# A change to a kernel

A Trainium2 kernel in Tile. Each change is traced through the code before it is run; then its result is given, and at the end why.

## The inputs

From the reference program:

~~~python
D_MODEL = 1024
BATCH = 1
SEQ = 512
DEPTH = 1
CHUNK = 64
GMLP_BLOCK = 128
GMLP_WIDTH = D_MODEL
GMLP_GROUPS = 8
GMLP_GROUP_DIM = GMLP_WIDTH // GMLP_GROUPS
MLSTM_HEADS = 4
MLSTM_HEAD_DIM = 256
MLSTM_WIDTH = MLSTM_HEADS * MLSTM_HEAD_DIM
CONV_K = 4
FFN_DIM = 4 * D_MODEL
EPS = 1e-6
OFF_U = 0
OFF_V = OFF_U + GMLP_WIDTH
OFF_Q = OFF_V + GMLP_WIDTH
OFF_K = OFF_Q + MLSTM_WIDTH
OFF_MV = OFF_K + MLSTM_WIDTH
OFF_O = OFF_MV + MLSTM_WIDTH
OFF_I = OFF_O + MLSTM_WIDTH
OFF_F = OFF_I + MLSTM_HEADS
OFF_GA = OFF_F + MLSTM_HEADS
OFF_GB = OFF_GA + D_MODEL
IN_COLS = OFF_GB + D_MODEL
kernel_name = "hybrid_gmlp_mlstm_adaln_block"
_first_inputs = setup_inputs
_narrow_inputs = setup_inputs
~~~

The reference program's inputs, by name, type and shape:

~~~text
x: float32 [1, 512, 1024]
c: float32 [1, 1024]
w_ada: float32 [1, 1024, 6144]
b_ada: float32 [1, 6144]
norm1_g: float32 [1, 1024]
w_in: float32 [1, 1024, 8200]
conv_w: float32 [1, 4, 2048]
conv_b: float32 [1, 2048]
mlstm_gate_b: float32 [1, 2, 4]
gmlp_ln_g: float32 [1, 1024]
gmlp_ln_b: float32 [1, 1024]
gmlp_ws: float32 [1, 8, 128, 128]
gmlp_bs: float32 [1, 8, 128]
mlstm_hn_g: float32 [1, 1024]
w_out: float32 [1, 1024, 1024]
norm2_g: float32 [1, 1024]
w_ff1: float32 [1, 1024, 4096]
w_ff2: float32 [1, 4096, 1024]
final_g: float32 [1024]
~~~

## The kernel

This version passes the check below. Parts that the changes do not touch are left out, as marked.

~~~python
from contextlib import ExitStack
import concourse.bass as bass
import concourse.tile as tile
from concourse import mybir
from concourse.masks import make_identity
from concourse._compat import with_exitstack
F32 = mybir.dt.float32
F32R = mybir.dt.float32r
BF16 = mybir.dt.bfloat16
AF = mybir.ActivationFunctionType
ALU = mybir.AluOpType
MS = {mybir.EngineType.PE, mybir.EngineType.DVE, mybir.EngineType.Activation, mybir.EngineType.Pool}
PSUM = bass.MemoryType.PSUM
P = 128
D = 1024
T = 512
KT = D // P
TB = T // P
H = 4
DH = 256
FF = 4096
EPS = 1e-6
NEG = -1e30
C_U, C_V, C_Q, C_K, C_MV, C_O, C_I, C_F, C_GA, C_GB = (
    0, 1024, 2048, 3072, 4096, 5120, 6144, 6148, 6152, 7176)
V_C = 0
# ... lines 27 to 32 left out
V_CB = 56
V_CW = 72
V_GBS = 136
V_GI = 144
V_GF = 145
NV = 146
ROW_PAD = 480
WSLOT = 1152
WAT = 12
@with_exitstack
def block_kernel(ctx, tc, vecs_d, rows_d, ws_d, x_d, w_ada, w_in, w_out, w_ff1, w_ff2, out_d):
    nc = tc.nc
    act, dve, pool, pe, sp = nc.scalar, nc.vector, nc.gpsimd, nc.tensor, nc.sync
    const = ctx.enter_context(tc.tile_pool(name="const", bufs=1))
    raws = ctx.enter_context(tc.tile_pool(name="raws", bufs=3))
    wpool = ctx.enter_context(tc.tile_pool(name="wpool", bufs=3))
    psum = ctx.enter_context(tc.tile_pool(name="psum", bufs=8, space=PSUM))
    def bank(nm):
        return psum.tile([P, 512], F32, tag="ps", name=nm)
    vecs = const.tile([P, NV], F32, name="vecs")
    ident = const.tile([P, P], F32, name="ident")
    make_identity(nc, ident)
    ones = const.tile([P, P], F32, name="ones")
    pool.memset(ones, 1.0)
    ones_b = const.tile([P, 2], BF16, name="ones_b")
    pool.memset(ones_b, 1.0)
    ones_r = const.tile([P, P], F32R, name="ones_r")
    dve.tensor_copy(out=ones_r, in_=ones)
    mhalf = const.tile([P, TB], F32, name="mhalf")
    pool.memset(mhalf, -0.5)
    def rsq(o, i):
        pool.tensor_scalar(out=o, in0=i, scalar1=EPS, scalar2=None, op0=ALU.add)
        pool.tensor_tensor(out=o, in0=o, in1=mhalf[:, 0:o.shape[-1]], op=ALU.pow)
    hs = const.tile([P, TB, H], F32, name="hs")
    ss2 = const.tile([P, TB], F32, name="ss2")
    rs2 = const.tile([P, TB], F32, name="rs2")
    const.tile([P, ROW_PAD // 4], F32, name="row_pad")
    a2 = const.tile([P, KT], F32, name="a2")
    b2 = const.tile([P, KT], F32, name="b2")
    bg = []
    def wtile(tg, nm, kk, n, at=0):
        slot = wpool.tile([P, WSLOT], F32R, tag=tg, name=nm)
        return slot[:, at:at + kk * n].rearrange("p (k c) -> p k c", k=kk)
    def load_split(src, kk, n, nm):
        raw = raws.tile([P, kk, n], F32, tag="raw", name="raw_" + nm)
        sp.dma_start(out=raw, in_=src.rearrange("(k p) c -> p k c", p=P))
        wh, wl = wtile("wh", "wh_" + nm, kk, n), wtile("wl", "wl_" + nm, kk, n)
        act.copy(out=wh, in_=raw)
        dve.tensor_sub(out=wl, in0=raw, in1=wh.bitcast(F32))
        if bg:
            bg.pop(0)()
        return wh, wl
    class Stream:
        def __init__(self, pieces, ahead):
            self.todo, self.done, self.ahead = list(pieces), [], ahead
        def prefetch(self, n):
            while self.todo and len(self.done) < n:
                self.done.append(load_split(*self.todo.pop(0)))
        def next(self):
            self.prefetch(self.ahead + 1)
            return self.done.pop(0)
    def pieces(w, col, n, nm):
        return [(w[k * P:(k + 2) * P, col:col + n], 2, n, f"{nm}{k}") for k in range(0, KT, 2)]
    def mm3(out, ah, al, bh, bl, start, stop):
        pe.matmul(out, lhsT=ah, rhs=bh, start=start, stop=False)
        pe.matmul(out, lhsT=ah, rhs=bl, start=False, stop=False)
        pe.matmul(out, lhsT=al, rhs=bh, start=False, stop=stop)
    xpool = ctx.enter_context(tc.tile_pool(name="xpool", bufs=1))
    yb = xpool.tile([P, TB, D], F32, name="yb")
    win = ExitStack()
    xnp = win.enter_context(tc.tile_pool(name="xnp", bufs=1))
    xh = [xnp.tile([P, T], F32R, name=f"xh{k}") for k in range(KT)]
    xl = [xnp.tile([P, T], F32R, name=f"xl{k}") for k in range(KT)]
    def block_fm(stream, nf, rh, rl, nm):
        banks = [bank(f"{nm}b{f}") for f in range(nf)]
        for k0 in range(0, KT, 2):
            wh, wl = stream.next()
            for f in range(nf):
                fs = slice(f * P, (f + 1) * P)
                for kk in range(2):
                    k = k0 + kk
                    mm3(banks[f], wh[:, kk, fs], wl[:, kk, fs], rh[k], rl[k], k == 0, k == KT - 1)
        stream.prefetch(stream.ahead)
        return banks
    def block_tm(stream, lh, ll, nm):
        banks = [bank(f"{nm}b{t}") for t in range(TB)]
        for k0 in range(0, KT, 2):
            wh, wl = stream.next()
            for t in range(TB):
                tsl = slice(t * P, (t + 1) * P)
                for kk in range(2):
                    k = k0 + kk
                    mm3(banks[t], lh[k][:, tsl], ll[k][:, tsl], wh[:, kk], wl[:, kk], k == 0, k == KT - 1)
        stream.prefetch(stream.ahead)
        return banks
    gpe = win.enter_context(tc.tile_pool(name="gates", bufs=1))
    li = gpe.tile([H, T], F32, name="li")
    lf = gpe.tile([H, T], F32, name="lf")
    glo = gpe.tile([64, T], F32, name="glo")
    st = ExitStack()
    stp = st.enter_context(tc.tile_pool(name="start", bufs=1, side="right"))
    araw = st.enter_context(tc.tile_pool(name="araw", bufs=8, side="right"))
    xs = [stp.tile([P, T], F32, name=f"xs{k}") for k in range(KT)]
    xt_banks = [bank(f"xt{k}") for k in range(KT - 1)]
    ss = stp.tile([P, TB], F32, name="ss")
    rs = stp.tile([P, TB], F32, name="rs")
    A1 = stp.tile([P, KT], F32, name="A1")
    B1 = stp.tile([P, KT], F32, name="B1")
    wg = stp.tile([P, KT, 8], F32, name="wg")
    wgs = stp.tile([P, KT, P], F32R, name="wgs")
    pool.memset(wgs.bitcast(F32), 0.0)
    CH = [(k, 1) for k in range(KT)]
    NC = len(CH)
    WARM = (9, 2, 4)
    DIRECT = [(4, 5, 6, 7)] + [()] * (NC - 1)
    NA = [1] + [2] * (NC - 1)
    AHEAD = 5
    ada_raw, w_raw, w_hl = {}, {}, {}
    def load_ada(c):
        k0, nk = CH[c]
        n = nk * P
        ada_raw[c] = []
        for kp in range(4):
            raw = araw.tile([P, 2, 2, n], F32, tag="araw", name=f"ar{c}{kp}")
            src = w_ada[kp * 256:(kp + 1) * 256, 0:2 * D].rearrange("(k p) (v c) -> p k v c", p=P, v=2)
            for kk in range(2):
                sp.dma_start(out=raw[:, kk], in_=src[:, kk, :, k0 * P:k0 * P + n])
            ada_raw[c].append(raw)
    def load_w(c, which):
        k0, nk = CH[c]
        col, n = ((C_Q, 512), (C_K, 256))[which]
        raw = stp.tile([P, nk, n], F32, tag="wraw", name=f"raw_s{c}{which}", bufs=5)
        sp.dma_start(out=raw, in_=w_in[k0 * P:(k0 + nk) * P, col:col + n].rearrange("(k p) c -> p k c", p=P))
        w_raw[(c, which)] = raw
    def s_tile(raw, c, which, nm):
        if which == 0:
            return wtile(nm, f"{nm}_s{c}0", *raw.shape[1:])
        return stp.tile(list(raw.shape), F32R, tag=nm + "1", name=f"{nm}_s{c}1", bufs=2)
    def round_w(c, which):
        raw = w_raw[(c, which)]
        wh = s_tile(raw, c, which, "wh")
        act.copy(out=wh, in_=raw)
        w_hl[(c, which)] = [wh]
    def sub_w(c, which):
        raw, wh = w_raw[(c, which)], w_hl[(c, which)][0]
        wl = s_tile(raw, c, which, "wl")
        dve.tensor_sub(out=wl, in0=raw, in1=wh.bitcast(F32))
        w_hl[(c, which)].append(wl)
    accs = {}
    def ada_rows(c, ks_):
# ... lines 183 to 185 left out
        if c not in accs:
            accs[c] = [stp.tile([P, 2, n], F32, tag=f"acc{q}", name=f"acc{c}{q}", bufs=2) for q in range(NA[c])]
# ... lines 188 to 195 left out
    cps = {}
    def sums(c, terms, first=True, last=True):
        nk = CH[c][1]
        if first:
            cps[c] = bank(f"cp{c}")
        todo = [(tile_, rhs, vi, f) for tile_, rhs in terms for vi in range(2) for f in range(nk)]
        for q, (tile_, rhs, vi, f) in enumerate(todo):
            o = nk * vi + f
            pe.matmul(cps[c][:, o:o + 1], lhsT=tile_[:, vi, f * P:(f + 1) * P], rhs=rhs, start=first and q == 0,
                      stop=last and q == len(todo) - 1)
    def raw_terms(c, ks_):
        return [(ada_raw[c][k // 2][:, k % 2], c_act[:, k:k + 1]) for k in ks_]
    def acc_terms(c):
        return [(acc, ones[:, 0:1]) for acc in accs[c]]
    def col_sums(c):
        sums(c, raw_terms(c, DIRECT[c]) + acc_terms(c))
    def scale_shift(c):
        k0, nk = CH[c]
        cp = cps[c]
        ks = slice(k0, k0 + nk)
        t1 = stp.tile([P, 2], F32, tag="t1", name=f"t1{c}", bufs=2)
        dve.scalar_tensor_tensor(out=t1[:, 0:nk], in0=cp[:, nk:2 * nk], scalar=1.0,
                                 in1=vecs[:, V_BSC1 + k0:V_BSC1 + k0 + nk], op0=ALU.add, op1=ALU.add)
        dve.tensor_add(out=B1[:, ks], in0=cp[:, 0:nk], in1=vecs[:, V_BSH1 + k0:V_BSH1 + k0 + nk])
        dve.tensor_mul(out=A1[:, ks], in0=t1[:, 0:nk], in1=vecs[:, V_N1 + k0:V_N1 + k0 + nk])
    def modulated(c):
        ks = range(CH[c][0], sum(CH[c]))
        for dst in (xh, xs):
            for k in ks:
                act.activation(dst[k], xt_banks[0] if k == 0 else xs[k], AF.Identity, scale=A1[:, k:k + 1],
                               bias=B1[:, k:k + 1])
    def low_x(k):
        dve.tensor_sub(out=xl[k], in0=xs[k], in1=xh[k].bitcast(F32))
    def mm_w(c, which, passes=range(3)):
        k0, nk = CH[c]
        wh, wl = w_hl[(c, which)]
        banks = qk_banks[4 * which:4 + 2 * which]
        for ps_ in passes:
            wx, xx = ((wh, xh), (wl, xh), (wh, xl))[ps_]
            for kk in range(nk):
                k = k0 + kk
                for f, bk in enumerate(banks):
                    pe.matmul(bk, lhsT=wx[:, kk, f * P:(f + 1) * P], rhs=xx[k], start=k == 0 and ps_ == 0,
                              stop=k == KT - 1 and ps_ == 2)
    def mm_gates(c):
        k0, nk = CH[c]
        for k in range(k0, k0 + nk):
            pe.matmul(g_bank, lhsT=wgs[:, k], rhs=xh[k], start=k == 0, stop=False)
            pe.matmul(g_bank, lhsT=wgs[:, k], rhs=xl[k], start=False, stop=k == KT - 1)
    xts = []
    for t in range(TB):
        xt = stp.tile([P, D], F32, tag="xt", name=f"xt_{t}", bufs=4)
        sp.dma_start(out=xt, in_=x_d[t * P:(t + 1) * P, :])
# ... lines 249 to 254 left out
    sp.dma_start(out=wg, in_=w_in[:, C_I:C_I + 8].rearrange("(k p) c -> p k c", p=P))
# ... lines 256 to 259 left out
    epsc = stp.tile([P, 1], F32, name="epsc")
    pool.memset(epsc, EPS)
    def gate_weights():
        for j in range(2):
            s0, d0, d1 = slice(4 * j, 4 * j + 4), slice(32 * j, 32 * j + 4), slice(64 + 32 * j, 68 + 32 * j)
            dve.tensor_copy(out=wgs[:, :, d0], in_=wg[:, :, s0])
            dve.tensor_sub(out=wgs[:, :, d1], in0=wg[:, :, s0], in1=wgs[:, :, d0].bitcast(F32))
    def transpose_x(t, k):
        pe.transpose(out=xt_banks[k][:, t * P:(t + 1) * P], in_=xts[t][:, k * P:(k + 1) * P], identity=ident)
    c_act = const.tile([P, KT], F32, name="c_act")
    with tc.manual_schedule(engines=MS):
        def warm(out, n):
            for _ in range(n):
                pe.matmul(out, lhsT=wgs[:, 0], rhs=wgs[:, 0:4].rearrange("p k c -> p (k c)")[:, 0:out.shape[-1]],
                          start=True, stop=True)
        warm(xt_banks[6], WARM[0])
        act.activation(c_act[:, 0:1], epsc, AF.Silu)
        for t in range(TB):
            sq = stp.tile([P, D], F32, tag="sq", name=f"sq_{t}", bufs=2)
# ... lines 279 to 297 left out
        act.copy(out=xs[2], in_=xt_banks[2])
# ... lines 299 to 309 left out
        act.copy(out=xs[3], in_=xt_banks[3])
# ... lines 311 to 314 left out
        act.copy(out=xs[4], in_=xt_banks[4])
        round_w(1, 0)
        act.copy(out=xs[5], in_=xt_banks[5])
        act.copy(out=xs[6], in_=xt_banks[6])
        round_w(1, 1)
        act.copy(out=xs[7], in_=xt_banks[7])
# ... lines 321 to 325 left out
        def rows_to(c, n):
            if c < NC:
                ada_rows(c, range(done[c], n))
                done[c] = n
# ... lines 330 to 356 left out
    ap_ = att.enter_context(tc.tile_pool(name="attn", bufs=1))
    gp = att.enter_context(tc.tile_pool(name="gatep", bufs=1, side="right"))
    qT, kT = [None] * 8, [None] * 8
    sel = gp.tile([32 + H, H, P], F32R, name="sel")
    mxr = gp.tile([32 + H, T], F32R, name="mxr")
# ... lines 362 to 365 left out
    for col, nm in ((C_GB, "gb0"), (C_O + 512, "o1"), (C_GB + 512, "gb1"), (C_V, "v0"),
                    (C_V + 512, "v1"), (C_U, "u0"), (C_U + 512, "u1"), (C_GA, "ga0"), (C_GA + 512, "ga1")):
        plan += pieces(w_in, col, 512, nm)
    NWO = 3
# ... lines 370 to 372 left out
    def evac_qk(ps_, dst, f, ch, nm, acc=None):
        if acc is None:
            acc = ap_.tile([P, T], F32, tag="cv", name="cv" + nm, bufs=3)
# ... lines 376 to 382 left out
        h_ = ap_.tile([P, T], F32R, tag=nm[0] + "h", name=nm + "h", bufs=5)
        l_ = ap_.tile([P, T], F32R, tag=nm[0] + "l", name=nm + "l", bufs=5)
        act.copy(out=h_, in_=acc)
        pool.tensor_sub(out=l_, in0=acc, in1=h_.bitcast(F32))
        dst[f] = (h_, l_)
    def gates_out():
        act.copy(out=glo, in_=g_bank[64:128, :])
        dve.scalar_tensor_tensor(out=li, in0=g_bank[0:4, :], scalar=vecs[0:4, V_GI:V_GI + 1], in1=glo[0:4, :],
                                 op0=ALU.add, op1=ALU.add)
        dve.scalar_tensor_tensor(out=lf, in0=g_bank[32:36, :], scalar=vecs[32:36, V_GF:V_GF + 1], in1=glo[32:36, :],
                                 op0=ALU.add, op1=ALU.add)
    def scratch(q):
        return yb[:, q // 2, (q % 2) * 512:(q % 2 + 1) * 512]
# ... lines 396 to 401 left out
    def weights(h):
        nb = bank(f"nm{h}")
        pe.matmul(nb, lhsT=sel[:, h, :], rhs=mxr, start=True, stop=True)
        w = ap_.tile([P, 10, P], F32, tag="wts", name=f"wts{h}", bufs=2)
        dg = ap_.tile([P, TB, P], F32, tag="cv", name=f"dg{h}", bufs=3)
# ... lines 407 to 419 left out
    def evac_v(banks, pr):
        h_ = ap_.tile([P, TB, 2, 258], F32R, tag="vh", name=f"vh{pr}")
        l_ = ap_.tile([P, TB, 2, 258], F32R, tag="vl", name=f"vl{pr}")
        pool.memset(h_[:, :, :, 256:258].bitcast(F32), 1.0)
        pool.memset(l_[:, :, :, 256:258].bitcast(F32), 0.0)
        for t in range(TB):
            src = banks[t].rearrange("p (h d) -> p h d", h=2)
            act.copy(out=h_[:, t, :, 0:256], in_=src)
            dve.tensor_sub(out=l_[:, t, :, 0:256], in0=src, in1=h_[:, t, :, 0:256].bitcast(F32))
        return h_, l_
    def scores(h):
        w, offs = weights(h)
        phs, pls = [], []
        for j in range(TB):
# ... lines 434 to 440 left out
            pt = ap_.tile([P, T], F32, tag="pt", name=f"pt{h}{j}", bufs=2)
# ... lines 442 to 444 left out
            ph = ap_.tile([P, n_], F32R, tag=f"ph{j}", name=f"ph{h}{j}", bufs=2)
            pl = ap_.tile([P, n_], F32R, tag=f"pl{j}", name=f"pl{h}{j}", bufs=2)
# ... lines 447 to 451 left out
    def attend(h, vh_, vl_, phs, pls, hn):
        hh = h % 2
        den = ap_.tile([P, TB], F32, tag="den", name=f"den{h}", bufs=2)
        stt = ap_.tile([P, TB, 6], F32, tag="bns", name=f"bns{h}", bufs=2)
        mv = ap_.tile([P, TB, 2], F32, tag="mv", name=f"mv{h}", bufs=2)
# ... lines 457 to 468 left out
        t2 = ap_.tile([P, TB], F32, tag="t2", name=f"t2{h}", bufs=2)
# ... lines 470 to 477 left out
    def sig_o(bk, half, t, pl_):
        so = pl_.tile([P, 512], F32, tag="cv" if half else "so", name=f"so{half}{t}", bufs=3 if half else 4)
        act.activation(so, bk, AF.Sigmoid)
        return so
    def evac_o(sos, half):
        for t in range(TB):
            so = sos(t)
            for hh in range(2):
                h = 2 * half + hh
                ysl = yb[:, t, h * DH:(h + 1) * DH]
                dve.scalar_tensor_tensor(out=ysl, in0=ysl, scalar=hs[:, t, h:h + 1],
                                         in1=so[:, hh * DH:(hh + 1) * DH], op0=ALU.mult, op1=ALU.mult)
    def evac_gb(banks, half, pl_):
        for t in range(TB):
            so = pl_.tile([P, 512], F32, tag="cv", name=f"sgb{half}{t}", bufs=3)
            act.activation(so, banks[t], AF.Sigmoid)
            ysl = yb[:, t, half * 512:(half + 1) * 512]
            dve.tensor_mul(out=ysl, in0=ysl, in1=so)
    hn = ap_.tile([P, D], F32, name="hn")
    sp.dma_start(out=hn, in_=rows_d[0].partition_broadcast(P))
# ... lines 498 to 513 left out
    mu = gp.tile([H, TB + 1], F32, name="mu")
# ... lines 515 to 522 left out
    for i in range(1, TB):
        fr = gp.tile([H, i * P], F32, name=f"fr{i}")
# ... lines 525 to 549 left out
    acols = ap_.tile([P, n], F32, name="acols")
    dve.tensor_copy(out=acols, in_=cols_ps[:, 0:n])
    enm = ap_.tile([P, TB, H], F32, name="enm")
    act.activation(enm.rearrange("p i h -> p (i h)"), cols_ps[:, n:n + TB * H], AF.Exp, scale=-1.0)
    causal = ap_.tile([P, P], F32, name="causal")
# ... lines 555 to 581 left out
    g_ = gm.enter_context(tc.tile_pool(name="gmlp", bufs=1))
    rowp = ctx.enter_context(tc.tile_pool(name="rowp", bufs=1, side="right"))
    mhs = ExitStack()
    mp = mhs.enter_context(tc.tile_pool(name="mhp", bufs=1, side="right"))
    ads = ExitStack()
    pp = ads.enter_context(tc.tile_pool(name="adap", bufs=1, side="right"))
    def ada_acc(base, nm):
        acc = pp.tile([P, D], F32, tag="acc", name="acc" + nm, bufs=2)
        def piece(k):
            raw = pp.tile([P, D], F32, tag="araw", name=f"ar{nm}{k}", bufs=3)
            sp.dma_start(out=raw, in_=w_ada[k * P:(k + 1) * P, base:base + D])
            if k == 0:
                dve.tensor_scalar(out=acc, in0=raw, scalar1=c_act[:, 0:1], scalar2=None, op0=ALU.mult)
            else:
                dve.scalar_tensor_tensor(out=acc, in0=raw, scalar=c_act[:, k:k + 1], in1=acc,
                                         op0=ALU.mult, op1=ALU.add)
        bg.extend([(lambda k=k: piece(k)) for k in range(KT)])
        return acc
    def flush():
        while bg:
            bg.pop(0)()
    def ada_row(acc, brow, nm):
        flush()
        row = rowp.tile([P, D], F32, name="row" + nm)
        sp.dma_start(out=row, in_=brow.partition_broadcast(P))
        ah = pp.tile([P, D], F32R, tag="ah", name="ah" + nm)
        act.copy(out=ah, in_=acc)
        al = pp.tile([P, D], F32R, tag="al", name="al" + nm)
        dve.tensor_sub(out=al, in0=acc, in1=ah.bitcast(F32))
        for hf in range(2):
# ... lines 612 to 617 left out
    def col_parts(acc, nm):
        flush()
        parts = []
        for q in range(3):
            b_ = pp.tile([P, D], BF16, name=f"ab{nm}{q}", tag=f"ab{q}", bufs=1)
            act.copy(out=b_, in_=acc)
            if q < 2:
                dve.tensor_sub(out=acc, in0=acc, in1=b_)
            parts.append(b_)
        return parts
    def ada_col(parts, nm):
        pb = bank(f"col{nm}")
        for k in range(KT):
            for q in range(3):
                pe.matmul(pb[:, k:k + 1], lhsT=parts[q][:, k * P:(k + 1) * P], rhs=ones_b[:, 0:1],
                          start=q == 0, stop=q == 2)
        return pb
    vg = [mp.tile([P, D], F32, tag="mv", name=f"vg{t}", bufs=8) for t in range(TB)]
    acc_g1 = ada_acc(2 * D, "g1")
    ug = [g_.tile([P, D], F32, name=f"ug{t}") for t in range(TB)]
    lng = g_.tile([P, D], F32, name="lng")
    lnb = g_.tile([P, D], F32, name="lnb")
    sp.dma_start(out=lng, in_=rows_d[1].partition_broadcast(P))
    sp.dma_start(out=lnb, in_=rows_d[2].partition_broadcast(P))
    ws = g_.tile([P, 8, P], F32, name="ws")
    sp.dma_start(out=ws, in_=ws_d)
    pool.memset(ws[64:128, :, 0:64], 0.0)
    gst = g_.tile([P, TB, 2, 6], F32, name="gst")
    gmv = g_.tile([P, TB, 2], F32, name="gmv")
    grs = g_.tile([P, TB], F32, name="grs")
    for half in range(2):
        cs = slice(half * 512, (half + 1) * 512)
# ... lines 650 to 657 left out
        cs = slice(half * 512, (half + 1) * 512)
# ... lines 659 to 680 left out
    for half in range(2):
        cs = slice(half * 512, (half + 1) * 512)
        b = block_tm(ws_in, xh, xl, f"ga{half}")
        for t in range(TB):
            so = g_.tile([P, 512], F32, tag="sg", name=f"sga{half}{t}", bufs=3)
# ... lines 686 to 688 left out
        for k in range(4 * half, 4 * half + 4):
# ... lines 690 to 692 left out
            hl = mp.tile([P, 2, T], F32R, tag="mv", name=f"mhl{k}", bufs=8)
# ... lines 694 to 699 left out
    LAST = 4
    ff = ExitStack()
    fp = ff.enter_context(tc.tile_pool(name="ffp", bufs=1))
    xr = yb
    for t in range(TB):
        sp.dma_start(out=xr[:, t, :], in_=x_d[t * P:(t + 1) * P, :])
    acc_g2 = ada_acc(5 * D, "g2")
    def pair_banks(nm, pr):
        return [[bank(f"{nm}{t}{hf}") for hf in range(2)] for t in (2 * pr, 2 * pr + 1)]
    def halves(src, nm):
        hl = []
        for q in range(2):
            h_ = fp.tile([P, 512], F32R, tag="hT", name=f"{nm}h{q}", bufs=32)
            l_ = fp.tile([P, 512], F32R, tag="hT", name=f"{nm}l{q}", bufs=32)
            act.copy(out=h_, in_=src[q])
            dve.tensor_sub(out=l_, in0=src[q], in1=h_.bitcast(F32))
            hl.append((h_, l_))
        return hl
    def load_wo(k):
        if k < NWO:
            wh, wl = ws_in.next()
            return [(wh[:, 0, hf * 512:(hf + 1) * 512], wl[:, 0, hf * 512:(hf + 1) * 512]) for hf in range(2)]
        raw = raws.tile([P, D], F32, tag="raw", name=f"raw_wo{k}")
        sp.dma_start(out=raw, in_=w_out[k * P:(k + 1) * P, :])
        if bg:
            bg.pop(0)()
        return halves([raw[:, 0:512], raw[:, 512:1024]], f"wo{k}")
    def mm_wo(t, k, banks):
        for hf in range(2):
            mm3(banks[hf], mh[k][:, blk[t]], ml[k][:, blk[t]], *wo[k][hf], k == 0, k == KT - 1)
# ... lines 730 to 743 left out
    def resid_norm(t, banks):
        for hf in range(2):
            cs = slice(hf * 512, (hf + 1) * 512)
            tmp = fp.tile([P, 512], F32, tag="tmp", name=f"rt{hf}{t}", bufs=2)
            dve.tensor_mul(out=tmp, in0=banks[hf], in1=g1[:, cs])
            dve.tensor_add(out=xr[:, t, cs], in0=xr[:, t, cs], in1=tmp)
        sc = fp.tile([P, D], F32, tag="sc", name=f"sc2{t}", bufs=2)
        act.activation(sc, xr[:, t, :], AF.Square, scale=1.0 / 32.0, accum_out=ss2[:, t:t + 1])
        rsq(rs2[:, t:t + 1], ss2[:, t:t + 1])
        dve.tensor_scalar(out=sc, in0=xr[:, t, :], scalar1=rs2[:, t:t + 1], scalar2=None, op0=ALU.mult)
        return sc
# ... lines 755 to 765 left out
    x2p = x2s.enter_context(tc.tile_pool(name="x2p", bufs=1, side="right"))
    def tr_banks(pr):
        return [bank(f"tr{pr}{q}") for q in range(4)]
    def transpose_n(t, sc, trb):
        for k in range(KT):
            o = (k % 2) * 256 + (t % 2) * P
            pe.transpose(out=trb[k // 2][:, o:o + P], in_=sc[:, k * P:(k + 1) * P], identity=ident)
    def ring(nm, dt=F32, shape=(2, 256)):
        return fp.tile([P] + list(shape), dt, tag="hT", name=nm, bufs=32)
    xn, x2 = {}, {}
    def mod_n(pr, trb):
        for kp in range(4):
            v = xn[pr, kp] = ring(f"xn{pr}{kp}")
            for kk in range(2):
                k = 2 * kp + kk
                act.activation(v[:, kk], trb[kp][:, kk * 256:(kk + 1) * 256], AF.Identity, scale=a2[:, k:k + 1],
                               bias=b2[:, k:k + 1])
            if pr == 1 and kp < 2:
                h_, l_ = ring(f"x2h{pr}{kp}", F32R), ring(f"x2l{pr}{kp}", F32R)
            else:
                h_ = x2p.tile([P, 2, 256], F32R, name=f"x2h{pr}{kp}")
                l_ = x2p.tile([P, 2, 256], F32R, name=f"x2l{pr}{kp}")
            dve.tensor_copy(out=h_, in_=v)
            dve.tensor_sub(out=l_, in0=v, in1=h_.bitcast(F32))
            x2[pr, kp] = (h_, l_)
    def half_op(pr, kh):
        return lambda kt: tuple(v[:, kt % 2] for v in x2[pr, 2 * kh + kt // 2])
# ... lines 793 to 798 left out
    for k0 in range(0, KT, 2):
        raw = raws.tile([P, 2, 512], F32, tag="raw", name=f"raw_f10{k0}")
        sp.dma_start(out=raw, in_=w_ff1[k0 * P:(k0 + 2) * P, 0:512].rearrange("(k p) c -> p k c", p=P))
        f10 += halves([raw[:, 0], raw[:, 1]], f"f10{k0}")
    for k in range(KT):
        mm_wo(3, k, wobB[1])
    scB.append(resid_norm(3, wobB[1]))
    trB = tr_banks(1)
    fb = [[bank(f"f10b{pr}{nh}") for nh in range(2)] for pr in range(2)]
    def block0(pr, k):
        xh_, xl_ = half_op(pr, k // 4)(k % 4)
        for f in range(4):
            fs = slice(f * P, (f + 1) * P)
            o = fb[pr][f // 2][:, (f % 2) * 256:(f % 2 + 1) * 256]
            mm3(o, f10[k][0][:, fs], f10[k][1][:, fs], xh_, xl_, k == 0 and f % 2 == 0, k == KT - 1 and f % 2 == 1)
    hq = {}
    def quad(n, kh, nh):
        pl_, tg, bf = (x2p, "q", 3) if nh else (raws, "raw", 3)
        raw = pl_.tile([P, 4, 256], F32, tag=tg, name=f"B{n}{kh}{nh}", bufs=bf)
        c0 = n * 512 + nh * 256
        sp.dma_start(out=raw, in_=w_ff1[kh * 512:(kh + 1) * 512, c0:c0 + 256].rearrange("(k p) c -> p k c", p=P))
        return raw
    def op_split(src, nm):
        wh, wl = wtile("wh", "wh_" + nm, 4, 256, WAT), wtile("wl", "wl_" + nm, 4, 256, WAT)
        act.copy(out=wh, in_=src)
        dve.tensor_sub(out=wl, in0=src, in1=wh.bitcast(F32))
        return wh, wl
    NB = FF // 512
    quads = {}
    def load_quads(n, kh):
        if n < NB:
            for nh in range(2):
                quads[n, kh, nh] = quad(n, kh, nh)
    def operands():
        for n in range(1, NB):
# ... lines 834 to 838 left out
            t1 = fp.tile([P, 4, 256], F32, tag="sc", name=f"T1{n}", bufs=2)
            dve.tensor_sub(out=t1, in0=b12, in1=b11)
            t2 = fp.tile([P, 4, 256], F32, tag="sc", name=f"T2{n}", bufs=2)
# ... lines 842 to 854 left out
    def prefetch_op(m):
        while len(opq) < m:
            o = next(ops_, None)
            if o is None:
                return
            opq.append(o)
    for k in range(KT):
        block0(0, k)
# ... lines 863 to 869 left out
    def relu2(dst, src):
        act.activation(dst, src, AF.Relu)
        act.activation(dst, dst, AF.Square)
# ... lines 873 to 876 left out
    for kp in range(2):
        a11, a12, a21, a22 = xn[0, kp], xn[0, kp + 2], xn[1, kp], xn[1, kp + 2]
        for nm, op, dst, i0, i1 in (("S1", dve.tensor_add, a22, a21, a22), ("S3", dve.tensor_sub, a21, a11, a21),
                                    ("S2", dve.tensor_sub, a11, a22, a11), ("S4", dve.tensor_sub, a12, a12, a11)):
            op(out=dst, in0=i0, in1=i1)
            hl = mp.tile([P, 2, 2, 256], F32R, tag="mv", name=f"{nm}hl{kp}", bufs=8)
            act.copy(out=hl[:, 0], in_=dst)
            dve.tensor_sub(out=hl[:, 1], in0=dst, in1=hl[:, 0].bitcast(F32))
            sx[nm, kp] = hl
# ... lines 886 to 889 left out
    def sum_op(nm):
        return lambda kt: tuple(sx[nm, kt // 2][:, q, kt % 2] for q in range(2))
    def product(xop, nm):
        prefetch_op(3)
        wh, wl = opq.pop(0)
        bk = bank(nm)
        for kt in range(4):
            xh_, xl_ = xop(kt)
            for f in range(2):
                fs = slice(f * P, (f + 1) * P)
                mm3(bk[:, f * 256:(f + 1) * 256], wh[:, kt, fs], wl[:, kt, fs], xh_, xl_, kt == 0 and f == 0,
                    kt == 3 and f == 1)
        prefetch_op(2)
        return bk.rearrange("p (f t) -> p f t", f=2)
    GROUPS = "WWWWWW"
    def minus_a21(n):
        if GROUPS[n:n + 1] == "W":
            dve.tensor_sub(out=hq[n, 0, 1], in0=hq[n, 0, 0], in1=hq[n, 0, 1])
    minus_a21(0)
    for n in range(1, NB):
# ... lines 910 to 912 left out
        c11, c12, c21, c22 = c[0, 0], c[1, 0], c[0, 1], c[1, 1]
        act.copy(out=c11, in_=product(half_op(0, 0), f"P1{n}"))
        dve.tensor_add(out=c12, in0=c11, in1=product(sum_op("S2"), f"P6{n}"))
        dve.tensor_add(out=c11, in0=c11, in1=product(half_op(0, 1), f"P2{n}"))
# ... lines 917 to 927 left out
    NF = len(GROUPS)
    NK = FF // P
    KF = 4 * NF
    def later(kind, pas):
        return {("W", 0): ("P1", "P2", "P7", "P3"), ("W", 1): ("P5", "P6", "P4"),
                ("S", 0): ("P2", "P3", "P2", "P3"), ("S", 1): ("P4", "E", "P4", "E")}[kind, pas]
    class Feed:
        def __init__(self, cols, order, make, ahead):
            self.todo = [(n, kh, cols[kh]) for n in order for kh in range(2)]
            self.make, self.have = make, []
            for _ in range(ahead):
                self.more()
        def more(self):
            if self.todo:
                n, kh, (jh, nm) = self.todo.pop(0)
                raw = self.make(f"{nm}{n}{len(self.todo)}")
                r0 = n * 512 + kh_rows[nm] * 256
                sp.dma_start(out=raw, in_=w_ff2[r0:r0 + 256, jh * 512:(jh + 1) * 512].rearrange("(k p) c -> p k c", p=P))
                self.have.append(raw)
        def get(self):
            return self.have.pop(0)
    kh_rows = {"F11": 0, "F21": 1, "F12": 0, "F22": 1}
    order = list(range(NF)) * 2
    left = Feed({0: (0, "F11"), 1: (0, "F21")}, order,
                lambda nm: raws.tile([P, 2, 512], F32, tag="raw", name=nm), 3)
    right = Feed({0: (1, "F12"), 1: (1, "F22")}, order,
                 lambda nm: pass_pool[0].tile([P, 2, 512], F32, tag="q2", name=nm, bufs=4), 0)
    pass_pool = []
    count = [0, 0]
    def w_pair(src, feed=None):
        i = count[0]
        count[0] += 1
        if i % 5 < 3:
            wh, wl = wtile("wh", f"wh_g{i}", 2, 512), wtile("wl", f"wl_g{i}", 2, 512)
        else:
            wh, wl = (pass_pool[0].tile([P, 2, 512], F32R, tag="wx" + q, name=f"w{q}_x{i}", bufs=2) for q in "hl")
        act.copy(out=wh, in_=src)
        dve.tensor_sub(out=wl, in0=src, in1=wh.bitcast(F32))
        if feed:
            feed.more()
        return wh, wl
    def hs_tile(q):
        return hsp.tile([P, 2, 256], F32R, tag="hs" + q, name=f"hs{q}{count[1]}", bufs=6)
    def hl(src):
        i = count[1]
        count[1] += 1
        if i < 2:
            both = fp.tile([P, 2, 2, 256], F32R, tag="sc", name=f"hs0{i}", bufs=2)
            h_, l_ = both[:, 0], both[:, 1]
        else:
            h_, l_ = hs_tile("h"), hs_tile("l")
        act.copy(out=h_, in_=src)
        pool.tensor_sub(out=l_, in0=src, in1=h_.bitcast(F32))
        return h_, l_
    def passes():
        for n in range(2):
            for nh in range(2):
                yield hl(hq[n, nh, 0]), w_pair(left.get(), left)
        for pas in range(2):
            for n, kind in enumerate(GROUPS):
                a11, a12, a21, a22 = hq[n, 0, 0], hq[n, 1, 0], hq[n, 0, 1], hq[n, 1, 1]
                if kind == "W" and pas == 0:
                    if n > 1:
                        yield hl(a11), w_pair(left.get(), left)
                        yield hl(a12), w_pair(left.get(), left)
                    b12, b22 = right.get(), right.get()
                    dve.tensor_sub(out=b12, in0=b22, in1=b12)
                    yield hl(a21), w_pair(b12, right)
                    dve.tensor_sub(out=a21, in0=a22, in1=a21)
                    dve.tensor_sub(out=a12, in0=a12, in1=a21)
                    dve.tensor_add(out=a11, in0=a21, in1=a11)
                    yield hl(a12), w_pair(b22, right)
                elif kind == "W":
                    b11, b12 = left.get(), right.get()
                    dve.tensor_sub(out=b12, in0=b12, in1=b11)
                    left.more()
                    yield hl(a11), w_pair(b12)
                    b22 = right.get()
                    dve.tensor_sub(out=b22, in0=b22, in1=b12)
                    right.more()
                    yield hl(a21), w_pair(b22)
                    b21 = left.get()
                    dve.tensor_sub(out=b21, in0=b21, in1=b22)
                    right.more()
                    yield hl(a22), w_pair(b21, left)
                else:
                    for a_ in ((a11, a12), (a21, a22))[pas]:
                        x_ = hl(a_)
                        yield x_, w_pair(left.get(), left)
                        yield x_, w_pair(right.get(), right)
    plan_ = [(0, key) for key in ("P1", "P2") * 2 + ("P7", "P3") * 2]
    plan_ += [(0, key) for kind in GROUPS[2:] for key in later(kind, 0)]
    plan_ += [(1, key) for kind in GROUPS for key in later(kind, 1)]
    gen = passes()
    ready = []
    def prefetch_step(m):
        while len(ready) < m:
            s_ = next(gen, None)
            if s_ is None:
                return
            ready.append(s_)
    prefetch_step(2)
    x2s.close()
    mhs.close()
    hsp = ff.enter_context(tc.tile_pool(name="hsp", bufs=1, side="right"))
    fing = hsp.tile([P, D], F32, name="fing")
    ps_stack = ExitStack()
    pass_pool.append(ps_stack.enter_context(tc.tile_pool(name="passes", bufs=1, side="right")))
    for _ in range(4):
        right.more()
    ws_ff = Stream([(w_ff2[k * P:(k + 1) * P, :], 1, D, f"f2{k}") for k in range(KF, NK - LAST)], 2)
    hsq = {}
    def hs_pair(kp):
        for th in range(2):
            hsq[kp, th] = hl(hq[kp // 2, kp % 2, th])
    acc_b, res = {}, {}
    def rtile(nm, t):
        res[nm, t] = hsp.tile([P, 512], F32, name=f"r{nm}{t}")
        return res[nm, t]
    def gated(nm, t, row, hf):
        cs = slice(hf * 512, (hf + 1) * 512)
        r_ = res[nm, t]
        dve.tensor_mul(out=r_, in0=r_, in1=g2[:, cs])
        dve.tensor_add(out=xr[:, row, cs], in0=xr[:, row, cs], in1=r_)
    def after(key):
        for t in range(2):
            b_ = acc_b.get((key, t))
            if key == "P1":
                act.copy(out=rtile("1", t), in_=b_)
            elif key == "P7":
                dve.tensor_add(out=rtile("7", t), in0=res["1", t], in1=b_)
            elif key == "P3":
                dve.tensor_add(out=rtile("3", t), in0=res["1", t], in1=b_)
            elif key == "P2":
                dve.tensor_add(out=res["1", t], in0=res["1", t], in1=b_)
            elif key == "P5":
                dve.tensor_add(out=res["3", t], in0=res["3", t], in1=b_)
                dve.tensor_add(out=rtile("5", t), in0=res["7", t], in1=b_)
            elif key == "P6":
                for nm in ("3", "7", "5"):
                    dve.tensor_add(out=res[nm, t], in0=res[nm, t], in1=b_)
    last_of = {key: max(i for i, p_ in enumerate(plan_) if p_[1] == key) for _, key in plan_}
    end0 = max(i for i, p_ in enumerate(plan_) if p_[0] == 0)
    jobs = {}
    for i_, keys in ((last_of["P7"] + 2, ("P1", "P7")), (end0 + 2, ("P3", "P2")),
                     (last_of["P5"] + 1, ("P5",)), (last_of["P6"] + 1, ("P6",))):
        jobs.setdefault(i_, []).extend(keys)
    NS = len(plan_)
    for i, (pas, key) in enumerate(plan_):
        prefetch_step(5)
        (h_, l_), (wh, wl) = ready.pop(0)
        first = (key, 0) not in acc_b
        for t in range(2):
            if first:
                acc_b[key, t] = bank(f"g{key}{t}")
            ts_ = slice(t * P, (t + 1) * P)
            for j in range(2):
                mm3(acc_b[key, t], h_[:, j, ts_], l_[:, j, ts_], wh[:, j], wl[:, j], first and j == 0,
                    i == last_of[key] and j == 1 and key != "P4")
        for key_ in jobs.get(i, ()):
            after(key_)
        if i == end0:
            sp.dma_start(out=fing, in_=rows_d[5].partition_broadcast(P))
        if NS - i <= 4:
            ws_ff.prefetch(max(0, 4 - (NS - i)))
        if i == NS - 2:
            hs_pair(KF // 2)
    ps_stack.close()
    lwp = ff.enter_context(tc.tile_pool(name="lwp", bufs=1, side="right"))
    o_banks = [[bank(f"ob{t}{hf}") for hf in range(2)] for t in range(2)]
    o_banks += [[acc_b["P4", t], bank(f"obr{t}")] for t in range(2)]
    late = [(nm, t, row + t, hf) for nm, row, hf in (("1", 0, 0), ("3", 0, 1), ("7", 2, 0), ("5", 2, 1)) for t in range(2)]
    def ff2_piece(k, last=False):
        if last:
            raw = raws.tile([P, 1, D], F32, tag="raw", name=f"raw_f2{k}")
            sp.dma_start(out=raw[:, 0, :], in_=w_ff2[k * P:(k + 1) * P, :])
            wh = lwp.tile([P, 1, D], F32R, tag="lwh", name=f"wh_f2{k}", bufs=LAST)
            wl = lwp.tile([P, 1, D], F32R, tag="lwl", name=f"wl_f2{k}", bufs=LAST)
            act.copy(out=wh, in_=raw)
            dve.tensor_sub(out=wl, in0=raw, in1=wh.bitcast(F32))
        else:
            wh, wl = ws_ff.next()
        if k % 2 == 0 and k > KF:
            hs_pair(k // 2)
        return wh, wl
    def mm_f2(k, t, hf, wh, wl, stop):
        cs = slice(hf * 512, (hf + 1) * 512)
        h_, l_ = (v[:, k % 2, (t % 2) * P:(t % 2 + 1) * P] for v in hsq[k // 2, t // 2])
        mm3(o_banks[t][hf], h_, l_, wh[:, 0, cs], wl[:, 0, cs], k == KF and (t < 2 or hf == 1), stop)
    for k in range(KF, NK - LAST):
        wh, wl = ff2_piece(k)
        for t in range(TB):
            for hf in range(2):
                mm_f2(k, t, hf, wh, wl, False)
        for _ in range(2):
            if late:
                gated(*late.pop(0))
    pcs = [ff2_piece(k, True) for k in range(NK - LAST, NK)]
    ss3 = fp.tile([P, TB, 3], F32, name="ss3")
    rs3 = fp.tile([P, TB], F32, name="rs3")
    def mm_last(o, t, cs, start):
        for p_, (wh, wl) in enumerate(pcs):
            k_ = NK - LAST + p_
            h_, l_ = (v[:, k_ % 2, (t % 2) * P:(t % 2 + 1) * P] for v in hsq[k_ // 2, t // 2])
            mm3(o, h_, l_, wh[:, 0, cs], wl[:, 0, cs], start and p_ == 0, p_ == LAST - 1)
    def add_out(o, t, cs, nm):
        n = cs.stop - cs.start
        tmp = fp.tile([P, 512], F32, tag="tmp", name="ot" + nm, bufs=2)
        dve.tensor_mul(out=tmp[:, 0:n], in0=o, in1=g2[:, cs])
        dve.tensor_add(out=xr[:, t, cs], in0=xr[:, t, cs], in1=tmp[:, 0:n])
    def square(sc, t, cs, q):
        act.activation(sc[:, cs], xr[:, t, cs], AF.Square, scale=1.0 / 32.0, accum_out=ss3[:, t, q:q + 1])
    def scaled(t, cs, nm):
        n = cs.stop - cs.start
        z = fp.tile([P, 512], F32, tag="hT", name="z" + nm, bufs=32)
        dve.tensor_mul(out=z[:, 0:n], in0=xr[:, t, cs], in1=fing[:, cs])
        return z[:, 0:n]
    def root(t):
        pool.tensor_tensor(out=rs3[:, t:t + 1], in0=rs3[:, t:t + 1], in1=mhalf[:, 0:1], op=ALU.pow)
    def ss_sum(t):
        dve.scalar_tensor_tensor(out=rs3[:, t:t + 1], in0=ss3[:, t, 0:1], scalar=EPS, in1=ss3[:, t, 1:2],
                                 op0=ALU.add, op1=ALU.add)
    lo_, hi_ = slice(0, 512), slice(512, D)
    for t in range(TB - 1):
        sc = fp.tile([P, D], F32, tag="sc", name=f"sc3{t}", bufs=2)
        zs = []
        for hf, cs in enumerate((lo_, hi_)):
            mm_last(o_banks[t][hf], t, cs, False)
            add_out(o_banks[t][hf], t, cs, f"{hf}{t}")
            square(sc, t, cs, hf)
            if hf == 1:
                ss_sum(t)
            zs.append(scaled(t, cs, f"{hf}{t}"))
        root(t)
        for z, cs in zip(zs, (lo_, hi_)):
            act.activation(xr[:, t, cs], z, AF.Copy, scale=rs3[:, t:t + 1])
            sp.dma_start(out=out_d[t * P:(t + 1) * P, cs], in_=xr[:, t, cs])
    t = TB - 1
    c2, c3 = slice(512, 768), slice(768, D)
    sc = fp.tile([P, D], F32, tag="sc", name=f"sc3{t}", bufs=2)
    mm_last(o_banks[t][0], t, lo_, False)
    add_out(o_banks[t][0], t, lo_, "l0")
    square(sc, t, lo_, 0)
    mm_last(o_banks[t][1][:, 0:256], t, c2, False)
    o_end = bank("obe")
    mm_last(o_end[:, 0:256], t, c3, True)
    add_out(o_banks[t][1], t, hi_, "l1")
    square(sc, t, c2, 1)
    ss_sum(t)
    add_out(o_end[:, 0:256], t, c3, "l2")
    square(sc, t, c3, 2)
    z = fp.tile([P, 512], F32, tag="hT", name="zl", bufs=32)
    dve.tensor_mul(out=z[:, 0:256], in0=xr[:, t, c2], in1=fing[:, c2])
    dve.tensor_add(out=rs3[:, t:t + 1], in0=rs3[:, t:t + 1], in1=ss3[:, t, 2:3])
    root(t)
    dve.tensor_mul(out=z[:, 256:512], in0=xr[:, t, c3], in1=fing[:, c3])
    dve.scalar_tensor_tensor(out=xr[:, t, lo_], in0=xr[:, t, lo_], scalar=rs3[:, t:t + 1], in1=fing[:, lo_],
                             op0=ALU.mult, op1=ALU.mult)
    sp.dma_start(out=out_d[t * P:(t + 1) * P, lo_], in_=xr[:, t, lo_])
    act.activation(xr[:, t, hi_], z, AF.Copy, scale=rs3[:, t:t + 1])
    sp.dma_start(out=out_d[t * P:(t + 1) * P, hi_], in_=xr[:, t, hi_])
    ff.close()
def kernel(x, c, w_ada, b_ada, norm1_g, w_in, conv_w, conv_b, mlstm_gate_b, gmlp_ln_g, gmlp_ln_b, gmlp_ws, gmlp_bs,
           mlstm_hn_g, w_out, norm2_g, w_ff1, w_ff2, final_g):
    import numpy as np
    import concourse.bacc as bacc
    from concourse.bass_utils import run_bass_kernel_spmd
    A = lambda v: np.ascontiguousarray(np.asarray(v))
    def fcol(v):
        return A(v).reshape(-1, P).T
# ... lines 1198 to 1214 left out
    arrays = {
# ... lines 1216 to 1222 left out
        "in_w_ff1": A(w_ff1)[0],
        "in_w_ff2": A(w_ff2)[0],
    }
    nc = bacc.Bacc("TRN2", target_bir_lowering=False, num_devices=1, dynamic_dma_scratch_size=2048)
    aps = [nc.dram_tensor(n, list(a.shape), F32, kind="ExternalInput").ap() for n, a in arrays.items()]
    out = nc.dram_tensor("out", [T, D], F32, kind="ExternalOutput").ap()
# ... lines 1229 to 1233 left out
~~~

## The check

Each version is built for the chip and then run in the instruction-level simulator with its race detector on. The run must end, and the outputs must be finite and agree with the reference within bounds. A version can fail by a data race, a semaphore race, a deadlock, NaN or inf, wrong values, a read of memory that it has not written, or a refusal by the build. The simulator fills memory that was never written with NaN and refuses most reads of bytes that still belong to an earlier tile. Tile gives a tile its slot at its first write; tiles of one tag take their slots in the order in which the code first writes them, while other ready work may be reordered; a deadlock over slots is found when the kernel is built.

## Change 1, to the kernel above

~~~diff
--- before.py
+++ after.py
@@ -901,7 +901,7 @@
                     kt == 3 and f == 1)
         prefetch_op(2)
         return bk.rearrange("p (f t) -> p f t", f=2)
-    GROUPS = "WWWWWW"
+    GROUPS = "WWWWWWW"
     def minus_a21(n):
         if GROUPS[n:n + 1] == "W":
             dve.tensor_sub(out=hq[n, 0, 1], in0=hq[n, 0, 0], in1=hq[n, 0, 1])
@@ -1035,7 +1035,6 @@
     pass_pool.append(ps_stack.enter_context(tc.tile_pool(name="passes", bufs=1, side="right")))
     for _ in range(4):
         right.more()
-    ws_ff = Stream([(w_ff2[k * P:(k + 1) * P, :], 1, D, f"f2{k}") for k in range(KF, NK - LAST)], 2)
     hsq = {}
     def hs_pair(kp):
         for th in range(2):
@@ -1044,11 +1043,16 @@
     def rtile(nm, t):
         res[nm, t] = hsp.tile([P, 512], F32, name=f"r{nm}{t}")
         return res[nm, t]
-    def gated(nm, t, row, hf):
+    def gated(nm, t, row, hf, eng=dve):
         cs = slice(hf * 512, (hf + 1) * 512)
         r_ = res[nm, t]
-        dve.tensor_mul(out=r_, in0=r_, in1=g2[:, cs])
-        dve.tensor_add(out=xr[:, row, cs], in0=xr[:, row, cs], in1=r_)
+        eng.tensor_mul(out=r_, in0=r_, in1=g2[:, cs])
+        eng.tensor_add(out=xr[:, row, cs], in0=xr[:, row, cs], in1=r_)
+    pcs = []
+    def last_piece(k):
+        raw = raws.tile([P, D], F32, tag="raw", name=f"raw_f2{k}")
+        sp.dma_start(out=raw, in_=w_ff2[k * P:(k + 1) * P, :])
+        return halves([raw[:, 0:512], raw[:, 512:1024]], f"f2{k}")
     def after(key):
         for t in range(2):
             b_ = acc_b.get((key, t))
@@ -1088,48 +1092,29 @@
             after(key_)
         if i == end0:
             sp.dma_start(out=fing, in_=rows_d[5].partition_broadcast(P))
-        if NS - i <= 4:
-            ws_ff.prefetch(max(0, 4 - (NS - i)))
-        if i == NS - 2:
-            hs_pair(KF // 2)
+        if NS - 5 <= i < NS - 5 + LAST:
+            pcs.append(last_piece(KF + i - (NS - 5)))
+        if i >= NS - 2:
+            hs_pair(KF // 2 + i - (NS - 2))
+        if i in (end0 + 4, end0 + 6):
+            gated("1", (i - end0) // 2 - 2, (i - end0) // 2 - 2, 0)
     ps_stack.close()
-    lwp = ff.enter_context(tc.tile_pool(name="lwp", bufs=1, side="right"))
     o_banks = [[bank(f"ob{t}{hf}") for hf in range(2)] for t in range(2)]
     o_banks += [[acc_b["P4", t], bank(f"obr{t}")] for t in range(2)]
-    late = [(nm, t, row + t, hf) for nm, row, hf in (("1", 0, 0), ("3", 0, 1), ("7", 2, 0), ("5", 2, 1)) for t in range(2)]
-    def ff2_piece(k, last=False):
-        if last:
-            raw = raws.tile([P, 1, D], F32, tag="raw", name=f"raw_f2{k}")
-            sp.dma_start(out=raw[:, 0, :], in_=w_ff2[k * P:(k + 1) * P, :])
-            wh = lwp.tile([P, 1, D], F32R, tag="lwh", name=f"wh_f2{k}", bufs=LAST)
-            wl = lwp.tile([P, 1, D], F32R, tag="lwl", name=f"wl_f2{k}", bufs=LAST)
-            act.copy(out=wh, in_=raw)
-            dve.tensor_sub(out=wl, in0=raw, in1=wh.bitcast(F32))
-        else:
-            wh, wl = ws_ff.next()
-        if k % 2 == 0 and k > KF:
-            hs_pair(k // 2)
-        return wh, wl
-    def mm_f2(k, t, hf, wh, wl, stop):
-        cs = slice(hf * 512, (hf + 1) * 512)
-        h_, l_ = (v[:, k % 2, (t % 2) * P:(t % 2 + 1) * P] for v in hsq[k // 2, t // 2])
-        mm3(o_banks[t][hf], h_, l_, wh[:, 0, cs], wl[:, 0, cs], k == KF and (t < 2 or hf == 1), stop)
-    for k in range(KF, NK - LAST):
-        wh, wl = ff2_piece(k)
-        for t in range(TB):
-            for hf in range(2):
-                mm_f2(k, t, hf, wh, wl, False)
-        for _ in range(2):
-            if late:
-                gated(*late.pop(0))
-    pcs = [ff2_piece(k, True) for k in range(NK - LAST, NK)]
+    for t in range(2):
+        gated("3", t, t, 1)
+        gated("7", t, 2 + t, 0, pool)
+        gated("5", t, 2 + t, 1, pool)
     ss3 = fp.tile([P, TB, 3], F32, name="ss3")
     rs3 = fp.tile([P, TB], F32, name="rs3")
     def mm_last(o, t, cs, start):
-        for p_, (wh, wl) in enumerate(pcs):
-            k_ = NK - LAST + p_
+        hf, c0 = cs.start // 512, cs.start % 512
+        part = slice(c0, c0 + cs.stop - cs.start)
+        for p_ in range(LAST):
+            k_ = KF + p_
             h_, l_ = (v[:, k_ % 2, (t % 2) * P:(t % 2 + 1) * P] for v in hsq[k_ // 2, t // 2])
-            mm3(o, h_, l_, wh[:, 0, cs], wl[:, 0, cs], start and p_ == 0, p_ == LAST - 1)
+            wh, wl = pcs[p_][hf]
+            mm3(o, h_, l_, wh[:, part], wl[:, part], start and p_ == 0, p_ == LAST - 1)
     def add_out(o, t, cs, nm):
         n = cs.stop - cs.start
         tmp = fp.tile([P, 512], F32, tag="tmp", name="ot" + nm, bufs=2)
@@ -1137,10 +1122,10 @@
         dve.tensor_add(out=xr[:, t, cs], in0=xr[:, t, cs], in1=tmp[:, 0:n])
     def square(sc, t, cs, q):
         act.activation(sc[:, cs], xr[:, t, cs], AF.Square, scale=1.0 / 32.0, accum_out=ss3[:, t, q:q + 1])
-    def scaled(t, cs, nm):
+    def scaled(t, cs, nm, eng):
         n = cs.stop - cs.start
         z = fp.tile([P, 512], F32, tag="hT", name="z" + nm, bufs=32)
-        dve.tensor_mul(out=z[:, 0:n], in0=xr[:, t, cs], in1=fing[:, cs])
+        eng.tensor_mul(out=z[:, 0:n], in0=xr[:, t, cs], in1=fing[:, cs])
         return z[:, 0:n]
     def root(t):
         pool.tensor_tensor(out=rs3[:, t:t + 1], in0=rs3[:, t:t + 1], in1=mhalf[:, 0:1], op=ALU.pow)
@@ -1152,12 +1137,12 @@
         sc = fp.tile([P, D], F32, tag="sc", name=f"sc3{t}", bufs=2)
         zs = []
         for hf, cs in enumerate((lo_, hi_)):
-            mm_last(o_banks[t][hf], t, cs, False)
+            mm_last(o_banks[t][hf], t, cs, t < 2 or hf == 1)
             add_out(o_banks[t][hf], t, cs, f"{hf}{t}")
             square(sc, t, cs, hf)
             if hf == 1:
                 ss_sum(t)
-            zs.append(scaled(t, cs, f"{hf}{t}"))
+            zs.append(scaled(t, cs, f"{hf}{t}", pool if t else dve))
         root(t)
         for z, cs in zip(zs, (lo_, hi_)):
             act.activation(xr[:, t, cs], z, AF.Copy, scale=rs3[:, t:t + 1])
@@ -1168,7 +1153,7 @@
     mm_last(o_banks[t][0], t, lo_, False)
     add_out(o_banks[t][0], t, lo_, "l0")
     square(sc, t, lo_, 0)
-    mm_last(o_banks[t][1][:, 0:256], t, c2, False)
+    mm_last(o_banks[t][1][:, 0:256], t, c2, True)
     o_end = bank("obe")
     mm_last(o_end[:, 0:256], t, c3, True)
     add_out(o_banks[t][1], t, hi_, "l1")
~~~

### Trace

1. The hunks in order.
- `GROUPS` grows from six W to seven. This alters NF, KF, `plan_`, both Feeds and the `minus_a21` calls.
- `ws_ff` is dropped.
- `gated` takes an engine. `pcs` and `last_piece` appear, using tags `raw` and `hT`.
- In the pass loop, last pieces load at NS-5..NS-2, `hs_pair` runs at NS-2 and NS-1, and `gated("1", ...)` runs at end0+4 and end0+6.
- `lwp`, `late`, `ff2_piece`, `mm_f2` and the middle k loop go. Six `gated` calls follow, four of them on `pool`.
- `mm_last` indexes `pcs[p_][hf]` with `part`.
- `scaled` takes an engine.
- The start flags become `t < 2 or hf == 1` for rows 0-2, and True for the `c2` product of row 3.

2. Constants: NF=7, NK=32, KF=28 and LAST=4, so `range(KF, NK - LAST)` is empty and the removed middle loop would have done no work. `minus_a21(7)` would find an empty slice; groups 0..6 get the subtraction. Group 7 stays plain and is consumed through k=28..31. The coverage of the contraction closes.

3. Does the generator match the plan? It yields 4 for n=0,1, then 2 each for those two groups, then 4 for each of n=2..6: 28 in pass 0. Pass 1 yields 3*7=21. `plan_` has 8+5*4=28, then 21, so NS=49 and end0=27. First trips are P1,P2,P1,P2; trip 24 is P1 of n=6; trip 48 is P4. Counts agree.

4. Do the Feeds run dry? Each holds 7*2*2=28 entries. Left gets: 4+5*2+7*2=28. Right gets: 7*2+7*2=28. Left starts 3 ahead and right 4 ahead, and each get is balanced by a `more`. Within pass 1, right pops F12 and then F22, which is the order that `b12` and `b22` want. Closed.

5. Jobs: the last P7 is 26, so P1 and P7 are emptied at 28; P3 and P2 at 29; the last P5 is 46, hence 47; the last P6 is 47, hence 48. All lie inside the loop. Would `gated("1", ...)` come too early? At i=31 the arguments are (0,0,0), at i=33 (1,1,0). `res["1", t]` gets its final addition at `key == "P2"` in trip 29, and the P3 job reads it before that. P5 and P6 touch only 3, 7 and 5. Tile tracks the dependency, so this is settled.

6. `g2` in the loop: its assignment is in left-out lines. No printed line between the start of the pass loop and the old first use assigns it, so the binding precedes the loop. That closes the moved read as far as the printed lines go.

7. Slots for `last_piece`. At i=44 `prefetch_step(5)` has already produced steps 44..48, so the generator's left raws are all traced before the new `raw` tiles. Each `last_piece` takes one of 3 `raw` slots, read by four instructions in `halves`. It also takes 4 `hT` tiles of 512 fp32, 16 in all. The writes that create the hq tiles are left out. If they fill the 32-slot ring, groups 0..6 had their last reads traced by then, giving 28 releasable slots against 16 needed, and only group 7 remains live. Those reads depend on `hs` slots released by matmuls of steps up to 48, not on these pieces, so no printed cycle appears.

8. `hs_pair(14)` at 47 and `hs_pair(15)` at 48 give keys (14,t),(15,t). `mm_last` uses k_=28..31 and `k_ // 2` = 14,14,15,15. Each tag `hsh`/`hsl` has 6 buffers; two remaining steps plus four pairs need 6. No reuse of a pending tile is required.

9. Slices in `mm_last`: lo_ gives hf=0, part 0:512; hi_ gives hf=1, 0:512; c2 gives hf=1, 0:256; c3 gives hf=1, 256:512. Halves are [P,512], so every weight slice is in bounds. The four `pool` calls of `gated` and the `scaled` calls on `pool` read and write only SBUF (`res`, `g2`, `xr`, `fing`, `z`), legal for that engine.

10. Start flags. For t=0,1 both banks `ob` are new and start is True. For t=2, hf=0 is the P4 bank, whose group was left open by `key != "P4"`, so False is right; hf=1 is `obr0`, new, True. For t=3, lo_ continues P4 with False. Then `mm_last(o_banks[t][1][:, 0:256], t, c2, True)` opens `obr1`.

11. Who writes columns 256:512 of `obr1`? In the old code `mm_f2` wrote `o_banks[3][1]` with `cs = slice(512, 1024)`, so all 512 columns held partial sums of the middle k range. `o_end` carried only the last four pieces for c3. That loop is gone. The remaining writer is the c2 product, with output `[:, 0:256]`. The c3 product goes to `o_end[:, 0:256]`, another tile.

12. Who reads them? The unchanged line `add_out(o_banks[t][1], t, hi_, "l1")` has `cs.stop - cs.start` = 512, and `dve.tensor_mul(out=tmp[:, 0:n], in0=o, in1=g2[:, cs])` takes the whole bank as in0. Columns 256:512 are therefore read with no writer under the name `obr1`. A `start=True` matmul does not fill them: the Trainium skill's PSUM page says that the first matmul of a group clears bits and not data, and unwritten bytes keep old data. The slot comes from the 8-slot `ps` ring after 14 accumulator banks, so those bytes belong to an earlier tile.

13. Does any scheduling hide it? The dependency on the c2 matmuls only puts the read after them, and they write only columns 0:256. No order supplies a writer for the other 256 columns. After that read, `add_out(o_end[:, 0:256], t, c3, "l2")` adds the real c3 product on top of whatever was taken.

14. Removed `lwp` frees space, and the added `raw` and `hT` tiles use existing slots of the same size, so no growth arises.

15. Weighing: the plan, feeds, slots and slices close on the printed lines. The read of `obr1` columns 256:512 is met on every schedule. The simulator refuses bytes of an earlier tile before a value comparison could count, so the forecast is a read of unwritten or stale PSUM at `add_out` "l1".

Verdict before the run: it reads memory that it has not written, or goes out of bounds (chance of passing: 3 in 100).

### Result

The version read memory that it had not written, or went out of bounds.

~~~text
RuntimeError: Attempt to read data for psum tensor obr1_7493 (id: 229) accessed memory that's potentially conflicting with
  - gP61_7011 (line 51, id: 221)
~~~

## Trying a fix

Step 12 found this fault: `obr1` is read over all 512 columns by `add_out` "l1", and the bytes named in the message belong to `gP61`, the second P6 accumulator. The repair narrows that read to the 256 columns that the `c2` product writes.

~~~diff
--- before.py
+++ after.py
@@ -1157,5 +1157,5 @@
     o_end = bank("obe")
     mm_last(o_end[:, 0:256], t, c3, True)
-    add_out(o_banks[t][1], t, hi_, "l1")
+    add_out(o_banks[t][1][:, 0:256], t, c2, "l1")
     square(sc, t, c2, 1)
     ss_sum(t)
~~~

The read now covers exactly what the `c2` product wrote, and `add_out` "l2" alone adds the `c3` product from `o_end`, so each column of row 3 is added once. `square` and `z` for `c2` need only `c2`. No tile or slot is added. Values remain the risk, since the refusal stopped the run before any comparison; the seventh group and the moved `gated` calls are first judged now. The counts closed, so passing is likely. Chance of passing: 91 in 100.

The patched version passed the check.

The run confirms that the narrowed read removes the refusal and that the outputs agree in the simulator; the patched version was not run on a chip. The patch cures the fault: the same instruction now takes only the 256 columns that have a writer, and "l2" supplies the other 256. It adds no order and gives up no part of the change. The seventh group and the `pool` calls passed together with it, and no run tested them alone.

## Why change 1 failed

The deciding rule, that bytes still belonging to an earlier tile may not be read, comes from the check's description. Before the change `mm_f2` protected the read: for k=24..27 it wrote the full bank, and `o_end` added the last four pieces.

A chip would be harmed (not run): old contents, likely the P6 sums, would be scaled by `g2` and added into columns 768:1024 of the last row block without an error.

The trace in hindsight. The forecast was right. Steps 11 and 12 decided it: they listed the writers of `obr1` and set them against the unchanged reader. Recounted: NF=7, KF=28, 28+21=49 steps, 28 gets on each feed, 16 new `hT` tiles and 14 accumulator banks before `ob00`. Step 6 rests on the left-out assignment of `g2`, and step 7 on the left-out creation of the hq tiles. The failing result shows only that the build went through and the run reached this read. The patched version, which keeps every other line, settles both doubts, along with the feeds, the start flags and the operands on `pool`, for the simulator only.

To carry over. When a change removes an accumulation loop and turns a later partial-width matmul into the group's first, compare the columns that matmul writes with the columns each unchanged reader of the bank takes. A start flag supplies no data for the rest of the bank.
